# A change to a kernel

A Trainium2 kernel in Tile for eight cores. Each change is traced through the code before it is run; then its result is given, and at the end why.

## The inputs

From the reference program:

~~~python
D_MODEL = 2048
BATCH = 1
SEQ = 512
DEPTH = 1
MEM_LEN = 256
ROPE_THETA = 500000.0
EPS = 1e-6
Q_BLOCK = 128
NEG = -1e30
NSA_HEADS = 16
NSA_KV_HEADS = 4
NSA_HPG = NSA_HEADS // NSA_KV_HEADS
NSA_DK = 96
NSA_DV = 64
NSA_ROT = NSA_DK // 4
CMP_BLOCK = 32
CMP_STRIDE = 16
SEL_BLOCK = 64
SEL_TOPK = 16
WINDOW = 512
MLA_HEADS = 16
MLA_NOPE = 64
MLA_ROPE = 32
MLA_DV = 64
MLA_Q_RANK = 512
MLA_KV_RANK = 256
XA_HEADS = 4
XA_DIM = 128
D_FF = 4 * D_MODEL
SPLITS = (NSA_HEADS * NSA_DK,
          NSA_KV_HEADS * NSA_DK, NSA_KV_HEADS * NSA_DV,
          NSA_KV_HEADS * NSA_DK, NSA_KV_HEADS * NSA_DV,
          NSA_KV_HEADS * NSA_DK, NSA_KV_HEADS * NSA_DV,
          NSA_HEADS * 3,
          MLA_Q_RANK, MLA_KV_RANK, MLA_ROPE,
          D_MODEL, D_MODEL)
D_IN = (NSA_HEADS * NSA_DK + 3 * NSA_KV_HEADS * (NSA_DK + NSA_DV) + NSA_HEADS * 3
        + MLA_Q_RANK + MLA_KV_RANK + MLA_ROPE + 2 * D_MODEL)
kernel_name = 'hybrid_nsa_mla_gated_block'
~~~

The reference program's inputs, by name, type and shape, before any split over the cores:

~~~text
x: bfloat16 [1, 512, 2048]
mem: bfloat16 [1, 256, 2048]
g_mix: bfloat16 [1, 2048]
w_in: bfloat16 [1, 2048, 8400]
cmp_pos_k: bfloat16 [1, 32, 96]
cmp_w1_k: bfloat16 [1, 3072, 96]
cmp_w2_k: bfloat16 [1, 96, 96]
cmp_pos_v: bfloat16 [1, 32, 64]
cmp_w1_v: bfloat16 [1, 2048, 64]
cmp_w2_v: bfloat16 [1, 64, 64]
mla_g_q: bfloat16 [1, 512]
mla_w_uq: bfloat16 [1, 512, 1536]
mla_g_kv: bfloat16 [1, 256]
mla_w_uk: bfloat16 [1, 256, 1024]
mla_w_uv: bfloat16 [1, 256, 1024]
w_o_nsa: bfloat16 [1, 1024, 2048]
w_o_mla: bfloat16 [1, 1024, 2048]
w_out: bfloat16 [1, 2048, 2048]
g_xattn: bfloat16 [1, 2048]
g_mem: bfloat16 [1, 2048]
xa_wq: bfloat16 [1, 2048, 512]
xa_wkv: bfloat16 [1, 2048, 1024]
xa_wo: bfloat16 [1, 512, 2048]
g_mlp: bfloat16 [1, 2048]
w_ff1: bfloat16 [1, 2048, 8192]
w_ff2: bfloat16 [1, 8192, 2048]
g_final: bfloat16 [2048]
~~~

## The kernel

This version passes the check below. Parts that the changes do not touch are left out, as marked.

~~~python
import numpy as np
import ml_dtypes
import concourse.bass as bass
from concourse import mybir
BF = mybir.dt.bfloat16
HF = mybir.dt.float16
F32 = mybir.dt.float32
AF = mybir.ActivationFunctionType
ALU = mybir.AluOpType
AX = mybir.AxisListType
C8 = ("core_a", "core_b", "hbm")
EPS = 1e-6
NEG = -1e30
D = 2048
def input_shard_spec():
    return {
        "w_o_nsa": (None, None, C8),
        "w_o_mla": (None, None, C8),
        "w_out": (None, None, C8),
        "xa_wq": (None, C8, None),
        "xa_wo": (None, None, C8),
        "mla_w_uq": (None, None, C8),
# ... lines 23 to 36 left out
    for tt in range(4):
# ... lines 38 to 47 left out
    def rope(dim):
        inv = (1.0 / (np.float32(500000.0) ** (np.arange(0, dim, 2, dtype=np.float32) / np.float32(dim)))).astype(np.float32)
        ang = np.arange(512, dtype=np.float32)[:, None] * inv[None, :]
        c, s = np.cos(ang), np.sin(ang)
        cc = np.concatenate([c, c], 1).reshape(4, 128, dim).transpose(1, 0, 2)
        ss = np.concatenate([-s, s], 1).reshape(4, 128, dim).transpose(1, 0, 2)
        return cc.reshape(128, -1), ss.reshape(128, -1)
# ... lines 55 to 60 left out
class _Driver:
    def __init__(self, slots):
        self.eng = dict(PE=0.0, ACT=0.0, DVE=0.0, POOL=0.0, SP=0.0)
        self.dma = 2.0
        self.ev = {}
        self.free = {k: [0.0] * n for k, n in slots.items()}
        self.gens = []
        self.n = 0
        self.base = 0.0
        self.end = 0.0
        self.rels = []
        self.sets = []
    def op(self, e, cost):
        t = max(self.eng[e], self.base)
        self.eng[e] = t + cost
        self.end = max(self.end, t + cost)
    def rel(self, r):
        self.rels.append(r)
    def set(self, e):
        self.sets.append((e, None))
    def transfer(self, e, us, lat):
        self.dma = max(self.dma, self.end + 0.5) + us
        self.sets.append((e, self.dma + lat))
    def spawn(self, name, prio, g):
        self.n += 1
        it = dict(name=name, prio=prio, g=g, t=self.end, n=self.n, held=0)
        try:
            it["need"] = next(g)
        except StopIteration:
            return
        self.gens.append(it)
    def lighter(self):
        return "DVE" if self.eng["DVE"] < self.eng["ACT"] else "ACT"
# ... lines 94 to 129 left out
def _n(ap):
    n = 1
    for d in ap.shape[1:]:
        n *= d
    return n
class _Eng:
    def __init__(self, k, eng, name):
        self.k, self.eng, self.name = k, eng, name
# ... lines 138 to 156 left out
def kernel(tc, ins, outs):
    nc = tc.nc
    V, S, T, SY = nc.vector, nc.scalar, nc.tensor, nc.sync
# ... lines 160 to 167 left out
    with st:
        P_ = st.enter_context(tc.sbuf_pool(name="persist", bufs=1))
        W1 = st.enter_context(tc.sbuf_pool(name="work1", bufs=1))
        W2 = st.enter_context(tc.sbuf_pool(name="work2", bufs=2))
        SM = st.enter_context(tc.sbuf_pool(name="small", bufs=4))
# ... lines 173 to 178 left out
        SC = 96.0 ** -0.5
        def acc():
            return psA.tile([128, 512], F32, tag="acc", name="acc")
        def accS():
            return psS.tile([128, 512], F32, tag="s", name="s")
        def fil():
            return psF.tile([128, 512], F32, tag="f", name="f")
        def as16(t, dt=HF):
            return t[:].bitcast(dt)
        def tps(dt=HF):
            return psT.tile([128, 1024], dt, tag="tp", name="tp")
        def sub(t, off, shape, dt=HF, p=128):
            n = 1
            for d in shape:
                n *= d
            e = 2 if dt == F32 else 1
            v = t[0:p, off // 2:off // 2 + n * e]
            if dt != HF:
                v = v.bitcast(dt)
            if len(shape) > 1:
                names = [f"a{i}" for i in range(len(shape))]
                v = v.rearrange("p (" + " ".join(names) + ") -> p " + " ".join(names), **dict(zip(names, shape)))
            return v
        o_all = [P_.tile([128, 8, 2, 256], HF, name=f"oall{h}") for h in range(2)]
        mx_all = [P_.tile([128, 8, 2, 256], HF, name=f"mxall{h}") for h in range(2)]
        h2_all = [P_.tile([128, 8, 516], BF, name=f"h2all{h}") for h in range(2)]
        rs_rcv = [P_.tile([128, 2, 256], BF, name=f"rsrcv{h}") for h in range(2)]
        of = [t[:].rearrange("p a b c -> p (a b c)") for t in o_all]
# ... lines 207 to 216 left out
        KB = 1024
        R0 = P_.tile([128, 8192], HF, name="R0")
        R1 = P_.tile([128, 16384], HF, name="R1")
        R2 = P_.tile([128, 8192], HF, name="R2")
        R3 = P_.tile([128, 8608], HF, name="R3")
        hT = P_.tile([128, 2, 512], F32, name="hT")
# ... lines 223 to 226 left out
        w_om = sub(R0, 4 * KB, [8, 256], BF)
        w_out = sub(R0, 8 * KB, [16, 256], BF)
        xh = sub(R1, 0, [16, 512])
        wg = sub(R1, 16 * KB, [16, 512], BF)
        memt = [sub(R1, 16 * KB, [2048]), hT[:].rearrange("p a b -> p (a b)").bitcast(HF)]
        memT = sub(R1, 20 * KB, [16, 128])
        wkv = sub(R1, 24 * KB, [16, 256], BF)
        wf1 = sub(R1, 0, [16, 1024], BF)
        a1a = sub(R3, 0, [16, 346], BF)
        a1q = sub(R3, 11072, [16, 192], BF)
# ... lines 237 to 239 left out
        w_xo = sub(R3, 12 * KB, [4, 256], BF)
        xT = sub(R3, 14 * KB, [2, 512], BF)
        o = [0]
        def r2(shape, dt=HF, p=128):
            n = (4 if dt == F32 else 2)
            for d in shape:
                n *= d
            off = o[0]
            o[0] += (n + 31) // 32 * 32
            return sub(R2, off, shape, dt, p)
        cT = [r2([6, 256]) for e in range(2)]
        krf = r2([2, 1, 32], F32)
# ... lines 252 to 255 left out
        qmn = r2([2, 2, 2, 96])
        wf2a = sub(R2, 0, [4, 2048], BF)
        cb = P_.tile([128, bft.shape[1]], BF, name="cb")
        cf = P_.tile([128, ft.shape[1]], F32, name="cf")
# ... lines 260 to 271 left out
        identh = P_.tile([128, 128], HF, name="identh")
        sg = P_.tile([128, 4, 512], HF, name="sg")
        sgt = sg[:].rearrange("p a b -> p (a b)")
        kvs = [sub(sgt, h * 960, [2, 240]) for h in range(2)]
        cgs = [sub(sgt, 1920 + h * 848, [2, 106], F32) for h in range(2)]
        qk = P_.tile([128, 4096], HF, name="qk")
# ... lines 278 to 281 left out
        mxs_ = [P_.tile([128, 516], HF, name=f"mxs{h}") for h in range(2)]
        mxs = [t[:, 0:512].rearrange("p (a b) -> p a b", a=2) for t in mxs_]
        h2s = [t[:].bitcast(BF) for t in mxs_]
        oT = [P_.tile([128, 2, 256], HF, name=f"oT{h}") for h in range(2)]
        rss = P_.tile([128, 2, 256], BF, name="rss")
        kx = P_.tile([128, 256], HF, name="kx")
        vx = P_.tile([128, 2, 128], HF, name="vx")
        gF = P_.tile([128, 256], F32, name="gF")
        gfin = P_.tile([8, 256], BF, name="gfin")
        r2s = P_.tile([128, 4], F32, name="r2s")
        gT = P_.tile([128, 48], F32, name="gT")
        rp = P_.tile([128, 4], F32, name="rp")
        E1s = ExitStack()
        E1 = E1s.enter_context(tc.sbuf_pool(name="early", bufs=1))
        E2 = E1s.enter_context(tc.sbuf_pool(name="early2", bufs=2))
        x = ins["x"][0]
        win = ins["w_in"][0]
        def wcols(off, n):
            return win[:, bass.ds(off, n)].rearrange("(k p) c -> p k c", p=128)
        all_recv = [t[:] for t in o_all + mx_all + h2_all + rs_rcv]
        cc = st.enter_context(tc.collective(replica_groups=[list(range(8))], shared_outs=all_recv, sems=30))
        sems = list(cc.sems)
        def rows(ap):
            return ap.rearrange("(k p) -> k p", p=128)
        g42 = E1.tile([48, 128], BF, name="g42")
        gB = E1.tile([128, 768], BF, name="gB")
        w_uq = E1.tile([128, 4, 192], BF, name="w_uq")
        w_uk = E1.tile([128, 2, 128], BF, name="w_uk")
        w_uv = E1.tile([128, 2, 128], BF, name="w_uv")
        w2k = E1.tile([96, 96], BF, name="w2k")
        w2v = E1.tile([64, 64], BF, name="w2v")
        pk = E1.tile([32, 96], BF, name="pk")
        pv = E1.tile([32, 64], BF, name="pv")
        xo = E1.tile([128, 4, 256], BF, name="xo")
        onesf = E1.tile([128, 128], F32, name="onesf")
        rb = E1.tile([128, 512], F32, name="rb")
        qT = E1.tile([96, 2, 512], HF, name="qT")
        kT = E1.tile([96, 2, 512], HF, name="kT")
        vv = E1.tile([128, 4, 3, 64], HF, name="vv")
        vm = E1.tile([128, 4, 128], HF, name="vm")
        kp = E1.tile([96, 2, 512], HF, name="kp")
        vp = E1.tile([64, 2, 512], HF, name="vp")
        gsg = E1.tile([128, 4, 2, 3], F32, name="gsg")
        posT = E1.tile([96, 64], F32, name="posT")
        kccT = E1.tile([96, 31], HF, name="kccT")
        vcc = [E1.tile([16, 64], HF, name=f"vcc{h}") for h in range(2)]
        K = _Driver(dict(A=2, S=2, T=2, O=1, F=1, P=2, PT=2, FS=2, FO=2, U=1, H=1, Q=2, G=2, XR=2))
        TT, VV, SS = T, V, S
        T, V, S = _Eng(K, TT, "PE"), _Eng(K, VV, "DVE"), _Eng(K, SS, "ACT")
        def st_(eng, ev=(), acq=()):
            return (eng, (ev,) if isinstance(ev, str) else tuple(ev), tuple(acq))
        def ld(out, in_, ev=None, us=0.5):
            K.op("SP", 0.06)
            K.dma = max(K.dma, K.end) + us
            if ev:
                K.sets.append((ev, K.dma + 2.0))
            return SY.dma_start(out=out, in_=in_)
        def send(ev, us, dst, src, acq, **kw):
            s = sems.pop(0)
            K.op("POOL", 0.5)
            cc.remote_dma_broadcast_einops(dst, src, remote_sem=s, **kw)
            cc.wait_inc(s, 16, acquire=[acq])
            K.transfer(ev, us, 1.5)
        def kxc(ap, p=128):
            return ap.rearrange("(k p) c -> p k c", p=p)
        def loads0():
            yield st_("SP")
            ld(xt[0], x[0:128, :], "x0", 1.6)
            ld(cb[:], bfd[:], "cb", 0.6)
            ld(g42[0:16, :], rows(ins["g_mix"][0]), "g", 0.05)
            ld(xt[1], x[128:256, :], "x1", 1.6)
            ld(a1a[:, :, 0:240], wcols(pid * 240 + 1536, 240), None, 5.5)
            ld(xt[2], x[256:384, :], "x2", 1.6)
            ld(a1a[:, :, 240:346], wcols(pid * 106 + 3456, 106), "a1", 2.5)
            ld(xt[3], x[384:512, :], "x3", 1.6)
            ld(g42[16:32, :], rows(ins["g_mem"][0]), None, 0.05)
            ld(g42[32:34, :], rows(ins["g_xattn"][0]), None, 0.05)
            ld(g42[34:36, :], rows(ins["g_mlp"][0]), None, 0.05)
            ld(pk[:], ins["cmp_pos_k"][0], None, 0.05)
            ld(pv[:], ins["cmp_pos_v"][0], "misc", 0.05)
            ld(a1q, wcols(pid * 192, 192), "a1q", 4.4)
            ld(cf[:], fd[:], None, 0.9)
            ld(gB[:, 0:512], ins["mla_g_q"][:, :].to_broadcast([128, 512]), None, 0.4)
            ld(gB[:, 512:768], ins["mla_g_kv"][:, :].to_broadcast([128, 256]), "cf", 0.3)
            ld(w_uq[:], kxc(ins["mla_w_uq"][0]), None, 1.1)
            ld(w_uk[:], kxc(ins["mla_w_uk"][0]), None, 0.4)
            ld(w_uv[:], kxc(ins["mla_w_uv"][0]), "wu", 0.4)
            wkvd = ins["xa_wkv"][0]
            ld(memt[0].bitcast(BF), ins["mem"][0, 0:128, :], "mem0", 1.6)
            ld(wkv[:, :, 0:128], kxc(wkvd[:, bass.ds(grp * 128, 128)]), None, 2.9)
            ld(wkv[:, :, 128:256], kxc(wkvd[:, bass.ds(grp * 128 + 512, 128)]), "wkv", 2.9)
            yield st_("SP", ("xh00", "xh01", "xh02", "xh03"))
            ld(memt[1].bitcast(BF), ins["mem"][0, 128:256, :], "mem1", 1.6)
            ld(w2k[:], ins["cmp_w2_k"][0], None, 0.1)
            ld(w2v[:], ins["cmp_w2_v"][0], "w2", 0.1)
            ld(xo[:], x[:, bass.ds(pid * 256, 256)].rearrange("(t p) c -> p t c", p=128), "xo", 0.8)
            ld(gfin[:], ins["g_final"].rearrange("(c f) -> c f", c=8), "gfin", 0.05)
            yield st_("SP", ("a10", "a11", "a12", "a13"))
            ld(w1k, ins["cmp_w1_k"][0].rearrange("(j d) c -> d j c", d=96), None, 2.5)
            ld(w1v, ins["cmp_w1_v"][0].rearrange("(j d) c -> d j c", d=64), "w1", 1.8)
            yield st_("SP", ("q0", "q1", "q2", "q3"))
            ld(w_on, kxc(ins["w_o_nsa"][0]), None, 1.6)
            ld(w_om, kxc(ins["w_o_mla"][0]), "wo", 1.6)
            ld(w_out, kxc(ins["w_out"][0]), "wout", 3.2)
            ld(w_xq, kxc(ins["xa_wq"][0]), None, 0.8)
            ld(w_xo, kxc(ins["xa_wo"][0]), "wx", 0.8)
        def loads1():
            yield st_("SP", ("memkv",))
            ld(wg[:, :, 0:256], wcols(pid * 256 + 4304, 256), None, 3.2)
            ld(wg[:, :, 256:512], wcols(pid * 256 + 6352, 256), "wg", 3.2)
        def loads2():
            yield st_("SP", ("gates",))
            for i in range(8):
                ld(wf1[:, i * 2:(i + 1) * 2, :], kxc(ins["w_ff1"][0][i * 256:(i + 1) * 256, :]), f"wf1{i}", 1.6)
                yield st_("SP", (f"wf1{i}",))
        def loads3():
            yield st_("SP", ("mk1", "mq2", "mq3"))
            w2d = ins["w_ff2"][0]
            for i in range(4):
                ld(wf2a[:, i:i + 1, :], kxc(w2d[i * 128:(i + 1) * 128, :]), f"wf2{i}", 1.6)
                yield st_("SP", (f"wf2{i}",))
            yield st_("SP", ("late",))
            for i in range(4):
                ld(late["wf2b"][:, i:i + 1, :], kxc(w2d[512 + i * 128:640 + i * 128, :]), f"wf2{i + 4}", 1.6)
                yield st_("SP", (f"wf2{i + 4}",))
        late = {}
        I32 = mybir.dt.int32
        def consts():
            yield st_("DVE", "cb")
            V.tensor_copy(identh[:], ident)
            V.memset(onesf[:], 1.0)
            K.set("identh")
            yield st_("PE", "g", "F")
            tp = as16(fil(), BF)
            T.transpose(tp[:, 0:16], g42[0:16, :], ident[0:16, 0:16])
            yield st_("DVE")
            V.tensor_copy(gT[:, 0:16], tp[:, 0:16])
            K.rel("F")
            K.set("gT")
            yield st_("PE", "misc", "F")
            tp = as16(fil(), BF)
            T.transpose(tp[0:96, 0:32], pk[:], ident[0:32, 0:32])
            T.transpose(tp[0:64, 32:64], pv[:], ident[0:32, 0:32])
            T.transpose(tp[:, 64:100], g42[0:36, :], ident[0:36, 0:36])
            yield st_("DVE")
            V.tensor_copy(posT[:, 0:32], tp[0:96, 0:32])
            V.tensor_copy(posT[0:64, 32:64], tp[0:64, 32:64])
            V.tensor_copy(gT[:, 16:36], tp[:, 80:100])
            K.rel("F")
            K.set("posT")
        def rope(x3, c3, s3, half, shape):
            ta = E2.tile(shape, F32, tag="ropea", name="ropea")
            tb = E2.tile(shape, F32, tag="ropeb", name="ropeb")
            V.tensor_tensor(ta[:], x3, c3, ALU.mult)
            V.tensor_tensor(tb[:, :, :, 0:half], x3[:, :, :, half:2 * half], s3[:, :, :, 0:half], ALU.mult)
            V.tensor_tensor(tb[:, :, :, half:2 * half], x3[:, :, :, 0:half], s3[:, :, :, half:2 * half], ALU.mult)
            V.tensor_tensor(x3, ta[:], tb[:], ALU.add)
        def rsqrt(v, n):
            y = SM.tile([128, n], F32, tag=f"rsy{n}", name="rsy")
            a = SM.tile([128, n], F32, tag=f"rsa{n}", name="rsa")
# ... lines 442 to 452 left out
        def x_rows(h):
            ss = SM.tile([128, 2], F32, tag="ss2", name="ss")
# ... lines 455 to 457 left out
            v = SM.tile([128, 2], F32, tag="v2", name="v")
            yy = SM.tile([128, 2], F32, tag="yy2", name="yy")
            a = SM.tile([128, 2], F32, tag="aa2", name="aa")
            p2 = SM.tile([128, 2], F32, tag="p2", name="p2")
            ip = SM.tile([128, 2], F32, tag="ip2", name="ip2")
# ... lines 463 to 486 left out
            yield st_("DVE")
            V.tensor_tensor(rp[:, 2 * h:2 * h + 2], yy[:], ip[:], ALU.mult)
            K.set(f"rp{2 * h}")
            K.set(f"rp{2 * h + 1}")
        def x_stage(h, b):
            hs = slice(h * 256, (h + 1) * 256)
            yield st_("PE", (f"xs{2 * h}", "gT"), "T")
            tp = tps(BF)
# ... lines 495 to 501 left out
            for k in range(4):
                kk_ = b * 4 + k
                S.activation(xh[:, kk_, hs], tp[:, k * 256:(k + 1) * 256], AF.Identity, scale=gT[:, kk_:kk_ + 1])
            K.set(f"xh{h}{b}")
            yield st_("DVE")
            for k in range(4):
                kk_ = b * 4 + k
                V.scalar_tensor_tensor(xl[:, kk_, hs], tp[:, k * 256:(k + 1) * 256], gT[:, kk_:kk_ + 1], xh[:, kk_, hs], ALU.mult, ALU.subtract)
            K.rel("T")
            K.set(f"xl{h}{b}")
        def a1_stage(h, t):
            tt = 2 * h + t
            ps = None
            for e, xx in enumerate((xh, xl)):
                for b in range(4):
                    yield st_("PE", ("a1", f"x{'hl'[e]}{h}{b}"), "S" if ps is None else "")
                    if ps is None:
                        ps = accS()
                    for k in range(b * 4, b * 4 + 4):
                        T.matmul(ps[:, 0:346], xx[:, k, tt * 128:(tt + 1) * 128], a1a[:, k, :], start=(k + e == 0), stop=(k + e == 16))
            yield st_("ACT", f"rp{tt}")
            S.activation(cgs[h][:, t, :], ps[:, 240:346], AF.Identity, scale=rp[:, tt:tt + 1])
            S.activation(kvs[h][:, t, :], ps[:, 0:240], AF.Identity, scale=rp[:, tt:tt + 1])
            K.rel("S")
            K.set(f"a1{tt}")
        def a1_send(h):
            yield st_("POOL", (f"a1{2 * h}", f"a1{2 * h + 1}"))
            send(f"cg{h}", 2.6, cg_all[h], cgs[h], cg_all[h], repeat="R p t c -> S p t R c")
            yield st_("POOL")
            send(f"kv{h}", 2.8, kv_all[h], kvs[h], kv_all[h], repeat="R p t c -> S p t R c")
        def q_stage(h, t):
# ... lines 533 to 543 left out
            qn = E2.tile([128, 1, 2, 96], F32, tag="qn", name="qn")
# ... lines 545 to 549 left out
            qn16 = W2.tile([128, 2, 96], HF, tag="sqb", name="qn16")
# ... lines 551 to 557 left out
            (V.tensor_copy if K.lighter() == "DVE" else S.copy)(qT[:, :, tt * 128:(tt + 1) * 128], tp[0:96, 0:256].rearrange("p (h c) -> p h c", h=2))
# ... lines 559 to 561 left out
        def mla_head(h):
            cv = cg_all[h].rearrange("p t r c -> p t (r c)")
            yield st_("ACT", (f"cg{h}",) + (("mk0", "mq0", "mq1") if h else ()), ("U",))
            ssq = SM.tile([128, 2, 2], F32, tag="ssq", name="ssq")
            rq = P_.tile([128, 2, 2], F32, name=f"rq{h}")
# ... lines 567 to 580 left out
        def mla_kr(h):
            cv = cg_all[h].rearrange("p t r c -> p t (r c)")
            yield st_("DVE", (f"cg{h}", "cf") + (("c0", "c1") if h else ()))
            V.memset(krn[:, :, :, 0:64], 0.0)
            V.tensor_copy(krf[:, :, 0, :], cv[:, :, 816:848])
            rope(krf[:], cbt[:, 2 * h:2 * h + 2, :].unsqueeze(2), sbt[:, 2 * h:2 * h + 2, :].unsqueeze(2), 16, [128, 2, 1, 32])
            V.tensor_copy(krn[:, 0, :, 64:96], krf[:, :, 0, :])
            V.tensor_tensor(krn[:, 1, :, 64:96], krf[:, :, 0, :], krn[:, 0, :, 64:96], ALU.subtract)
            K.set(f"krn{h}")
# ... lines 590 to 656 left out
            (V.tensor_copy if K.lighter() == "DVE" else S.copy)(qmTa[:, :, :, tt * 128:(tt + 1) * 128], tp[0:96, 0:512].rearrange("p (e h c) -> p e h c", e=2, h=2))
            K.rel("A")
            K.set(f"mq{tt}")
        def nsa_prep(h):
            kvv = kv_all[h].rearrange("p t r c -> p t (r c)")
            yield st_("DVE", (f"kv{h}", "cf"))
            kk = E2.tile([128, 2, 3, 96], HF, tag="kk", name="kk")
# ... lines 664 to 689 left out
        def compress(h, which):
# ... lines 691 to 700 left out
            xs = E2.tile([96, 16], F32, tag="gx", name="gx")
            uu = E2.tile([96, 16], F32, tag="gu", name="gu")
            g = E2.tile([96, 16], HF, tag="gg", name="gg")
# ... lines 704 to 729 left out
        def unit(tt, hh, kind):
            nk = tt + 1
            h = tt // 2
            qs_ = slice(tt * 128, (tt + 1) * 128)
            if kind == 2:
                terms = [(qmT[0][:, hh, qs_], kmT[0][:, hh, :]), (qmT[1][:, hh, qs_], kmT[0][:, hh, :]), (qmT[0][:, hh, qs_], kmT[1][:, hh, :])]
# ... lines 736 to 745 left out
            nm = SM.tile([128, 1], F32, tag="nm", name="nm")
            V.tensor_reduce(nm[:], s[:, 0:nk * 128], AX.X, ALU.max, negate=True)
            yield st_("ACT", (), "P")
            p = E2.tile([128, 512], HF, tag="p", name="p")
# ... lines 750 to 754 left out
            for k in range(nk):
                T.transpose(tp[:, k * 128:(k + 1) * 128], p[:, k * 128:(k + 1) * 128], identh[:])
            K.rel("P")
            yield st_("ANY", (), ("PT",))
            pt = E2.tile([128, 512], HF, tag="pt", name="pt")
            (V.tensor_copy if K.lighter() == "DVE" else S.copy)(pt[:, 0:nk * 128], tp[:, 0:nk * 128])
# ... lines 761 to 763 left out
            for k in range(nk):
                v = vm[:, k, hh * 64:(hh + 1) * 64] if kind == 2 else vv[:, k, kind + 1, :]
                T.matmul(o, pt[:, k * 128:(k + 1) * 128], v, start=(k == 0), stop=(k == nk - 1))
            K.rel("PT")
            left[tt] -= 1
            if left[tt] == 0:
                K.set(f"units{tt}")
        def cmp_unit(tt, hh):
# ... lines 772 to 778 left out
            nm = SM.tile([128, 1], F32, tag="nm", name="nm")
            V.tensor_reduce(nm[:], s[:, 0:nb], AX.X, ALU.max, negate=True)
            yield st_("ACT", (), "P")
            p = E2.tile([128, 512], HF, tag="p", name="p")
# ... lines 783 to 785 left out
            tp = tps()
            T.transpose(tp[0:15, 0:128], p[:, 0:15], identh[:])
            if tt >= 2:
                T.transpose(tp[0:16, 128:256], p[:, 15:31], identh[:])
            K.rel("P")
            yield st_("DVE", (), ("PT",))
            pt = E2.tile([128, 512], HF, tag="pt", name="pt")
            V.tensor_copy(pt[0:15, 0:128], tp[0:15, 0:128])
# ... lines 794 to 798 left out
            if tt >= 2:
                T.matmul(ops_[tt][:, 0, hh, :], pt[0:16, 128:256], vcc[1][:], start=False, stop=True)
            K.rel("PT")
            left[tt] -= 1
            if left[tt] == 0:
                K.set(f"units{tt}")
        def attention(tt, prio):
            h, t = tt // 2, tt % 2
            yield st_("DVE", (f"mk{h}",) + ((f"started{tt - 1}",) if tt else ()), "O")
            sums[tt] = P_.tile([128, 4, 2], F32, name=f"sums{tt}")
            ops_[tt] = psO.tile([128, 4, 2, 64], F32, tag="o", name="o")
            left[tt] = 8
            K.set(f"O{tt}")
            K.set(f"started{tt}")
            for kind in (2, 0, 1):
                for hh in range(2):
                    K.spawn(f"att{tt}", prio, unit(tt, hh, kind))
            for hh in range(2):
                K.spawn(f"att{tt}", prio, cmp_unit(tt, hh))
            yield st_("DVE", (f"units{tt}", f"gsg{h}"))
            rs = SM.tile([128, 4, 2], F32, tag="rsum", name="rsum")
            V.reciprocal(rs[:], sums[tt][:])
            for hh in range(2):
                g = gsg[:, tt, hh, :]
                gt = SM.tile([128, 3], F32, tag="gt", name="gt")
                V.tensor_scalar(gt[:], g, 0.5, 0.5, ALU.mult, ALU.add)
                V.tensor_tensor(rs[:, 0:3, hh], rs[:, 0:3, hh], gt[:], ALU.mult)
            if tt == 0:
                V.tensor_scalar(rs[:, 0, :], rs[:, 0, :], valid, None, ALU.mult)
            tmp = W1.tile([128, 4, 128], F32, tag="otmp", name="otmp")
            V.tensor_tensor(tmp[:].rearrange("p k (h c) -> p k h c", h=2), ops_[tt][:], rs[:].unsqueeze(3).to_broadcast([128, 4, 2, 64]), ALU.mult)
            K.rel("O")
            yield st_("DVE")
            on = E2.tile([128, 2, 128], HF, tag="on", name="on")
            V.tensor_tensor(tmp[:, 0, :], tmp[:, 0, :], tmp[:, 1, :], ALU.add)
            V.tensor_tensor(on[:, 0, :], tmp[:, 0, :], tmp[:, 2, :], ALU.add)
            V.tensor_copy(on[:, 1, :], tmp[:, 3, :])
            yield st_("PE", (), "T")
            tp = tps()
            for i in range(2):
                T.transpose(tp[:, i * 128:(i + 1) * 128], on[:, i, :], identh[:])
            yield st_("ACT")
            S.copy(oT[h][:, :, t * 128:(t + 1) * 128], tp[:, 0:256].rearrange("p (i c) -> p i c", i=2))
            K.rel("T")
            K.set(f"att{tt}")
            if t:
                yield st_("POOL", (f"att{tt - 1}",))
                send(f"o{h}", 2.9, o_all[h][:], oT[h][:], o_all[h][:], repeat="R p i c -> S p R i c")
        def gates():
            for tt in range(4):
                yield st_("DVE", (f"rp{tt}", "identh", "a12", "a13"))
                dg = W1.tile([128, 128], F32, tag="gz", name="diag")
                V.tensor_scalar(dg[:], ident, rp[:, tt:tt + 1], None, ALU.mult)
                yield st_("PE", (), "F")
                ps = fil()
                T.matmul(ps[:, 0:128], onesf[:], dg[:], start=True, stop=True)
                yield st_("ACT")
                S.copy(rb[:, tt * 128:(tt + 1) * 128], ps[:, 0:128])
                K.rel("F")
            for m in range(4):
                ps = None
                for b in range(8):
                    yield st_("PE", ["wg", "a12", "a13"] + [f"xh{i}{j}" for i in range(2) for j in range(4)], "" if b else "F")
                    if ps is None:
                        ps = fil()
                    for k in range(b * 2, b * 2 + 2):
                        T.matmul(ps[:], wg[:, k, m * 128:(m + 1) * 128], xh[:, k, :], start=(k == 0), stop=(k == 15))
                yield st_("DVE")
                gz = W1.tile([128, 512], F32, tag="gz", name="gz")
                V.tensor_tensor(gz[:], ps[:], rb[:], ALU.mult)
                K.rel("F")
                yield st_("ACT", ("kv0", "kv1"))
                S.activation(sg[:, m, :], gz[:], AF.Tanh, scale=0.5)
            K.set("sg")
            yield st_("PE", ("xo", "q0", "q1", "q2", "q3", "a12", "a13"), "F")
            K.set("gates")
            tp = as16(fil(), BF)
            for m in range(2):
                for t in range(4):
                    T.transpose(tp[:, m * 512 + t * 128:m * 512 + (t + 1) * 128], xo[:, t, m * 128:(m + 1) * 128], ident)
            yield st_("DVE")
            V.tensor_copy(xT, tp.rearrange("p (m c) -> p m c", m=2))
            K.rel("F")
            K.set("xT")
        def memory():
            for m in range(2):
                yield st_("ACT", (f"mem{m}",))
                ss = SM.tile([128, 1], F32, tag="ss", name="ss")
                S.activation(memT.rearrange("p k c -> p (k c)"), memt[m].bitcast(BF), AF.Square, accum_out=ss[:])
                yield st_("DVE")
                r = SM.tile([128, 1], F32, tag="rs", name="rs")
                V.tensor_scalar(r[:], ss[:], D * EPS, None, ALU.add)
                rsqrt(r[:], 1)
                V.tensor_scalar(memt[m], memt[m].bitcast(BF), r[:], float(D) ** 0.5, ALU.mult, ALU.mult)
                for b in range(2):
                    yield st_("PE", ("posT", "identh"), "F")
                    tp = as16(fil())
                    tv = tp.rearrange("p (k c) -> p k c", k=8)
                    for k in range(8):
                        T.transpose(tv[:, k, :], memt[m][:, (b * 8 + k) * 128:(b * 8 + k + 1) * 128], identh[:])
                    yield st_("DVE")
                    V.tensor_tensor(memT[:, b * 8:b * 8 + 8, :], tv,
                                    gT[:, 16 + b * 8:24 + b * 8].unsqueeze(2).to_broadcast([128, 8, 128]), ALU.mult)
                    K.rel("F")
                yield st_("PE", "wkv", "F")
                ps = fil()
                for k in range(16):
                    T.matmul(ps[:, 0:128], wkv[:, k, 0:128], memT[:, k, :], start=(k == 0), stop=(k == 15))
                yield st_("PE")
                for k in range(16):
                    T.matmul(ps[:, 128:256], memT[:, k, :], wkv[:, k, 128:256], start=(k == 0), stop=(k == 15))
                yield st_("ANY")
                cp = V.tensor_copy if K.lighter() == "DVE" else S.copy
                cp(kx[:, m * 128:(m + 1) * 128], ps[:, 0:128])
                cp(vx[:, m, :], ps[:, 128:256])
                K.rel("F")
            K.set("memkv")
            K.set("kx")
            yield st_("PE", "gfin", "F")
            ps = fil()
            T.matmul(ps[:, 0:256], sel8, gfin[:], start=True, stop=True)
            yield st_("ANY")
            V.tensor_copy(gF[:], ps[:, 0:256])
            K.rel("F")
        def partial_ss(src, dst, t1):
            sq = W2.tile([128, 2, 256], BF, tag="sqb", name="sq")
            S.activation(sq[:], src, AF.Square)
            for t in range(2):
                for m in range(2):
                    T.matmul(dst[:, t:t + 1], sq[:, m, t * 128:(t + 1) * 128], ones1, start=(m == 0), stop=(m == 1))
        def tail(h):
            hs = slice(h * 256, (h + 1) * 256)
            for m in range(2):
                ps = None
                for ab, w in ((0, w_on), (1, w_om)):
                    yield st_("PE", ("wo", f"o{h}", "sg"), "" if ab else "A")
                    if ps is None:
                        ps = acc()
                    for r in range(8):
                        T.matmul(ps[:, ab * 256:(ab + 1) * 256], w[:, r, m * 128:(m + 1) * 128], o_all[h][:, r, ab, :], start=(r == 0), stop=(r == 7))
                yield st_("DVE", (), "H")
                tt_ = W1.tile([128, 512], F32, tag="t1", name="t1")
                t1, t2 = tt_[:, 0:256], tt_[:, 256:512]
                V.scalar_tensor_tensor(t1, sg[:, m, hs], 1.0, ps[:, 0:256], ALU.add, ALU.mult)
                V.scalar_tensor_tensor(t2, sg[:, 2 + m, hs], 1.0, ps[:, 256:512], ALU.add, ALU.mult)
                V.tensor_tensor(mxs[h][:, m, :], t1, t2, ALU.add)
                K.rel("A")
                K.rel("H")
            yield st_("POOL")
            send(f"mx{h}", 2.9, mx_all[h][:], mxs[h], mx_all[h][:], repeat="R p i c -> S p R i c")
            ps = None
            for m in range(2):
                yield st_("PE", (f"mx{h}", "wout", "xT"), "" if m else "A")
                if ps is None:
                    ps = acc()
                for k in range(16):
                    T.matmul(ps[:, m * 256:(m + 1) * 256], w_out[:, k, m * 128:(m + 1) * 128], mx_all[h][:, k // 2, k % 2, :], start=(k == 0), stop=(k == 15))
            yield st_("DVE", (), "H")
            V.scalar_tensor_tensor(hT[:, :, hs], ps[:].rearrange("p (m c) -> p m c", m=2), 0.5, xT[:, :, hs], ALU.mult, ALU.add)
            hgf = W1.tile([128, 2, 256], F32, tag="t1", name="hgf")
            hg = W1.tile([128, 2, 2, 256], BF, tag="hg", name="hg")
            for m in range(2):
                V.tensor_scalar(hgf[:, m, :], hT[:, m, hs], gT[:, 32 + m:33 + m], None, ALU.mult)
            K.rel("A")
            yield st_("ACT", (), "Q")
            S.copy(hg[:, 0], hgf[:])
            sq = W2.tile([128, 2, 256], BF, tag="sqb", name="sq")
            S.activation(sq[:], hT[:, :, hs], AF.Square)
            yield st_("DVE")
            V.tensor_tensor(hg[:, 1], hgf[:], hg[:, 0], ALU.subtract)
            yield st_("PE", (), "A")
            pss = acc()
            for t in range(2):
                for m in range(2):
                    T.matmul(pss[:, t:t + 1], sq[:, m, t * 128:(t + 1) * 128], ones1, start=(m == 0), stop=(m == 1))
            K.rel("Q")
            yield st_("DVE", ("kv0", "kv1", "kT1", "kp1"))
            V.tensor_copy(qs[h][:, :, 128].rearrange("p (d q) -> p d q", q=2), pss[:, 0:2].unsqueeze(1).to_broadcast([128, 4, 2]))
            K.rel("A")
            for i in range(2):
                yield st_("PE", "wx", "A")
                ps = acc()
                for j in range(2):
                    hd = 2 * i + j
# ... lines 983 to 988 left out
            K.rel("H")
            yield st_("POOL")
            send(f"qr{h}", 1.5, q_rcv[h], qs[h], q_rcv[h], rearrange="R p S c -> S p R c")
            yield st_("DVE", (f"qr{h}",))
            qf = SM.tile([128, 129], F32, tag="qf", name="qf")
            V.tensor_reduce(qf[:], q_rcv[h].rearrange("p r c -> p c r"), AX.X, ALU.add)
            ss = qf[:, 128:129]
            qx = SM.tile([128, 2, 128], BF, tag="qx", name="qx")
# ... lines 997 to 999 left out
            yield st_("PE", "kx", "F")
            s = fil()
            for e in range(2):
                T.matmul(s[:, 0:256], qx[:, e, :], kx[:], start=(e == 0), stop=(e == 1))
            rx = SM.tile([128, 1], F32, tag="rx", name="rx")
# ... lines 1005 to 1007 left out
            nm = SM.tile([128, 1], F32, tag="nmx", name="nm")
# ... lines 1009 to 1011 left out
            p = W2.tile([128, 256], HF, tag="sqb", name="px")
            sm = SM.tile([128, 1], F32, tag="smx", name="smx")
            S.activation(p[:], s[:, 0:256], AF.Exp, bias=nm[:], scale=rx[:], accum_out=sm[:])
            yield st_("DVE")
            V.reciprocal(sm[:], sm[:])
            V.tensor_scalar(p[:], p[:], sm[:], None, ALU.mult)
            K.rel("F")
            yield st_("PE", (), "F")
            tp = as16(fil())
            for m in range(2):
                T.transpose(tp[:, m * 128:(m + 1) * 128], p[:, m * 128:(m + 1) * 128], identh[:])
            K.rel("Q")
            yield st_("DVE", (), "Q")
            pt = W2.tile([128, 256], HF, tag="sqb", name="ptx")
            V.tensor_copy(pt[:], tp[:, 0:256])
            K.rel("F")
            yield st_("PE", (), "F")
            ps = fil()
            for m in range(2):
                T.matmul(ps[:, 0:128], vx[:, m, :], pt[:, m * 128:(m + 1) * 128], start=(m == 0), stop=(m == 1))
# ... lines 1032 to 1034 left out
            K.rel("F")
            yield st_("POOL")
            send(f"ox{h}", 0.8, ox_all[h], oxs[h], ox_all[h], repeat="R p c -> S p R c")
            yield st_("PE", (f"ox{h}", "wx"), "A")
            ps = acc()
            for m in range(2):
                for k in range(4):
                    T.matmul(ps[:, m * 256:(m + 1) * 256], w_xo[:, k, m * 128:(m + 1) * 128],
                             ox_all[h][:, 2 * k:2 * k + 2, :].rearrange("p q c -> p (q c)"), start=(k == 0), stop=(k == 3))
            yield st_("DVE", (), "Q")
            V.tensor_tensor(hT[:, :, hs], ps[:].rearrange("p (m c) -> p m c", m=2), hT[:, :, hs], ALU.add)
            for m in range(2):
                V.tensor_scalar(h2s[h][:, m * 256:(m + 1) * 256], hT[:, m, hs], gT[:, 34 + m:35 + m], None, ALU.mult)
            K.rel("A")
            sq = W2.tile([128, 2, 256], BF, tag="sqb", name="sq")
            S.activation(sq[:], hT[:, :, hs], AF.Square)
            yield st_("PE", (), "A")
            pss = acc()
            for t in range(2):
                for m in range(2):
# ... lines 1055 to 1057 left out
            hl = W2.tile([128, 2, 2], BF, tag="hl", name="hl")
# ... lines 1059 to 1061 left out
            K.rel("A")
            yield st_("POOL")
            send(f"h2{h}", 2.9, h2_all[h][:], h2s[h], h2_all[h][:], repeat="R p c -> S p R c")
            yield st_("ACT", (), "Q")
            hb = W2.tile([128, 2, 256], BF, tag="sqb", name="hb")
            S.copy(hb[:], hT[:, :, hs])
            yield st_("PE", (), "A")
            tp = as16(acc(), BF)
            for t in range(2):
                for m in range(2):
# ... lines 1072 to 1075 left out
            K.rel("A")
            send(f"rs{h}", 0.4, rs_rcv[h][:], rss[:], rs_rcv[h][:], rearrange="R (S a) t c -> S (R a) t c", sizes={"a": 16})
        def open_late():
            yield st_("DVE", ("att0", "att1", "att2", "att3", "xT", "kx"))
            E1s.close()
            L = st.enter_context(tc.sbuf_pool(name="late", bufs=1))
            L2 = st.enter_context(tc.sbuf_pool(name="late2", bufs=2))
            late.update(L=L, L2=L2, wf2b=L.tile([128, 4, 2048], BF, name="wf2b"))
            K.set("late")
        y = sub(qk, 0, [8, 512], BF)
        def ff1(h):
            hs = slice(h * 256, (h + 1) * 256)
            yield st_("DVE", f"h2{h}")
            ssr = SM.tile([128, 2], F32, tag="ssr", name="ssr")
# ... lines 1090 to 1092 left out
            for f in range(8):
                ps = None
                for b in range(4):
                    yield st_("PE", ["att3"] + [f"wf1{i}" for i in range(8)], "" if b else "S")
                    if ps is None:
                        ps = accS()
                    for k in range(b * 4, b * 4 + 4):
                        T.matmul(ps[:, 0:256], wf1[:, k, f * 128:(f + 1) * 128], h2_all[h][:, k // 2, (k % 2) * 256:(k % 2 + 1) * 256], start=(k == 0), stop=(k == 15))
                yield st_("DVE")
                rl = late["L2"].tile([128, 256], BF, tag="rl", name="rl") if "L2" in late else W2.tile([128, 256], BF, tag="sqb", name="rl")
                S.activation(rl[:], ps[:, 0:256], AF.Relu)
                V.tensor_tensor(y[:, f, hs], rl[:], rl[:], ALU.mult)
                K.rel("S")
            K.set(f"y{h}")
        def ff2(tt):
            yield st_("ACT", (f"y{tt // 2}", "late"), ("FS",))
            fs = late["L2"].tile([128, D], BF, tag="fs", name="fs")
            for c in range(4):
                ps = None
                for b in range(2):
                    yield st_("PE", [f"wf2{i}" for i in range(8)], "" if b else "T")
                    if ps is None:
                        ps = tps()[:].bitcast(F32)
                    for f in range(b * 4, b * 4 + 4):
                        T.matmul(ps, y[:, f, tt * 128:(tt + 1) * 128], (late["wf2b"] if b else wf2a)[:, f % 4, c * 512:(c + 1) * 512], start=(f == 0), stop=(f == 7))
                yield st_("ANY")
                if K.lighter() == "DVE":
                    V.tensor_scalar(fs[:, c * 512:(c + 1) * 512], ps, r2s[:, tt:tt + 1], None, ALU.mult)
                else:
                    S.activation(fs[:, c * 512:(c + 1) * 512], ps, AF.Identity, scale=r2s[:, tt:tt + 1])
                K.rel("T")
            yield st_("POOL")
            send(f"ff{tt}", 1.5, ff_rcv[tt], fs[:], ff_rcv[tt], rearrange="R (S a) c -> S (R a) c", sizes={"a": 16})
            K.rel("FS")
        def final(tt):
            h, t = tt // 2, tt % 2
            yield st_("PE", (f"ff{tt}", f"rs{h}"), ("A", "FO"))
            ps = acc()
            T.matmul(ps[:, 0:256], ident, rs_rcv[h][:, t, :], start=True, stop=False)
            for c in range(8):
                T.matmul(ps[:, 0:256], wsel[:, 112 - 16 * c:240 - 16 * c], ff_rcv[tt][:, c * 256:(c + 1) * 256], start=False, stop=(c == 7))
            yield st_("ACT")
            junk = late["L"].tile([128, 256], BF, tag="junkf", name="junkf")
            ss = SM.tile([128, 1], F32, tag="ssf", name="ssf")
# ... lines 1137 to 1140 left out
            rf = SM.tile([128, 1], F32, tag="rf", name="rf")
            V.tensor_scalar(rf[:], ps[:, 256:257], 1.0 / D, EPS, ALU.mult, ALU.add)
            rsqrt(rf[:], 1)
            fo = late["L2"].tile([128, 256], BF, tag="fo", name="fo")
            V.scalar_tensor_tensor(fo[:], ps[:, 0:256], rf[:], gF[:], ALU.mult, ALU.mult)
            K.rel("A")
            yield st_("POOL")
            send(f"fin{tt}", 1.5, fin[tt], fo[:], fin[tt], repeat="R p f -> S p R f")
            K.rel("FO")
            yield st_("SP", f"fin{tt}")
            for c in range(8):
                ld(out[0, tt * 128:(tt + 1) * 128, c * 256:(c + 1) * 256].rearrange("(r a) f -> a r f", a=16),
# ... lines 1153 to 1167 left out
            K.spawn(f"mla{h}", pr, mla_kr(h))
            K.spawn(f"mla{h}", pr, mla_head(h))
            for t in range(2):
                K.spawn(f"mla{h}", pr, mla_c(h, t))
            K.spawn(f"mla{h}", pr, mla_k(h))
            for t in range(2):
                K.spawn(f"mla{h}", pr, mla_q(h, t))
            K.spawn(f"cmp{h}", pr, compress(h, "k"))
            K.spawn(f"cmp{h}", pr, compress(h, "v"))
        for tt in range(4):
            K.spawn(f"q{tt}", -1, q_stage(tt // 2, tt % 2))
        K.spawn("attn0", -2, attention(0, -2))
        K.spawn("attn1", -2, attention(1, -2))
        K.spawn("attn2", 2, attention(2, 2))
        K.spawn("attn3", 3, attention(3, 3))
        K.spawn("gates", 1, gates())
        K.spawn("memory", -3, memory())
        K.spawn("tail0", -4, tail(0))
        K.spawn("tail1", 1, tail(1))
        K.spawn("late", 3, open_late())
        K.spawn("ff10", 14, ff1(0))
        K.spawn("ff11", 16, ff1(1))
        for tt in range(4):
            K.spawn(f"ff2{tt}", 15 + tt // 2, ff2(tt))
            K.spawn(f"fin{tt}", 5, final(tt))
        ET = mybir.EngineType
        with tc.manual_schedule(engines={ET.PE, ET.Activation, ET.DVE, ET.Pool, ET.SP}):
            K.run(nc)
~~~

## The check

Each version is built for the chip and then run in the instruction-level simulator with its race detector on. The run must end, and the outputs must be finite and agree with the reference within bounds. A version can fail by a data race, a semaphore race, a deadlock, NaN or inf, wrong values, a read of memory that it has not written, or a refusal by the build. The simulator fills memory that was never written with NaN and refuses most reads of bytes that still belong to an earlier tile. Tile gives a tile its slot at its first write; tiles of one tag take their slots in the order in which the code first writes them, while other ready work may be reordered; a deadlock over slots is found when the kernel is built.

## Change 1, to the kernel above

~~~diff
--- before.py
+++ after.py
@@ -325,17 +325,17 @@
         posT = E1.tile([96, 64], F32, name="posT")
         kccT = E1.tile([96, 31], HF, name="kccT")
         vcc = [E1.tile([16, 64], HF, name=f"vcc{h}") for h in range(2)]
-        K = _Driver(dict(A=2, S=2, T=2, O=1, F=1, P=2, PT=2, FS=2, FO=2, U=1, H=1, Q=2, G=2, XR=2))
+        K = _Driver(dict(Z=1, A=2, S=2, T=2, O=1, F=1, P=2, PT=2, FS=2, FO=2, U=1, H=1, Q=2, G=2, XR=2))
         TT, VV, SS = T, V, S
         T, V, S = _Eng(K, TT, "PE"), _Eng(K, VV, "DVE"), _Eng(K, SS, "ACT")
         def st_(eng, ev=(), acq=()):
             return (eng, (ev,) if isinstance(ev, str) else tuple(ev), tuple(acq))
-        def ld(out, in_, ev=None, us=0.5):
-            K.op("SP", 0.06)
+        def ld(out, in_, ev=None, us=0.5, q=None):
+            K.op("SP" if q is None else "ACT", 0.06)
             K.dma = max(K.dma, K.end) + us
             if ev:
                 K.sets.append((ev, K.dma + 2.0))
-            return SY.dma_start(out=out, in_=in_)
+            return (SY if q is None else nc.scalar).dma_start(out=out, in_=in_)
         def send(ev, us, dst, src, acq, **kw):
             s = sems.pop(0)
             K.op("POOL", 0.5)
@@ -390,20 +390,20 @@
             ld(wg[:, :, 0:256], wcols(pid * 256 + 4304, 256), None, 3.2)
             ld(wg[:, :, 256:512], wcols(pid * 256 + 6352, 256), "wg", 3.2)
         def loads2():
-            yield st_("SP", ("gates",))
+            yield st_("ACT", ("sg0", "sg1"))
             for i in range(8):
-                ld(wf1[:, i * 2:(i + 1) * 2, :], kxc(ins["w_ff1"][0][i * 256:(i + 1) * 256, :]), f"wf1{i}", 1.6)
-                yield st_("SP", (f"wf1{i}",))
+                ld(wf1[:, i * 2:(i + 1) * 2, :], kxc(ins["w_ff1"][0][i * 256:(i + 1) * 256, :]), f"wf1{i}", 1.6, S)
+                yield st_("ACT", (f"wf1{i}",))
         def loads3():
-            yield st_("SP", ("mk1", "mq2", "mq3"))
+            yield st_("ACT", ("mk1", "mq2", "mq3"))
             w2d = ins["w_ff2"][0]
             for i in range(4):
-                ld(wf2a[:, i:i + 1, :], kxc(w2d[i * 128:(i + 1) * 128, :]), f"wf2{i}", 1.6)
-                yield st_("SP", (f"wf2{i}",))
-            yield st_("SP", ("late",))
+                ld(wf2a[:, i:i + 1, :], kxc(w2d[i * 128:(i + 1) * 128, :]), f"wf2{i}", 1.6, S)
+                yield st_("ACT", (f"wf2{i}",))
+            yield st_("ACT", ("late",))
             for i in range(4):
-                ld(late["wf2b"][:, i:i + 1, :], kxc(w2d[512 + i * 128:640 + i * 128, :]), f"wf2{i + 4}", 1.6)
-                yield st_("SP", (f"wf2{i + 4}",))
+                ld(late["wf2b"][:, i:i + 1, :], kxc(w2d[512 + i * 128:640 + i * 128, :]), f"wf2{i + 4}", 1.6, S)
+                yield st_("ACT", (f"wf2{i + 4}",))
         late = {}
         I32 = mybir.dt.int32
         def consts():
@@ -844,34 +844,39 @@
             if t:
                 yield st_("POOL", (f"att{tt - 1}",))
                 send(f"o{h}", 2.9, o_all[h][:], oT[h][:], o_all[h][:], repeat="R p i c -> S p R i c")
-        def gates():
-            for tt in range(4):
-                yield st_("DVE", (f"rp{tt}", "identh", "a12", "a13"))
+        def gates(h):
+            hs = slice(h * 256, (h + 1) * 256)
+            for tt in range(2 * h, 2 * h + 2):
+                yield st_("DVE", (f"rp{tt}", "identh", "a12", "a13"), "Z")
                 dg = W1.tile([128, 128], F32, tag="gz", name="diag")
                 V.tensor_scalar(dg[:], ident, rp[:, tt:tt + 1], None, ALU.mult)
                 yield st_("PE", (), "F")
                 ps = fil()
                 T.matmul(ps[:, 0:128], onesf[:], dg[:], start=True, stop=True)
+                K.rel("Z")
                 yield st_("ACT")
                 S.copy(rb[:, tt * 128:(tt + 1) * 128], ps[:, 0:128])
                 K.rel("F")
-            for m in range(4):
+            for mm in range(2):
                 ps = None
-                for b in range(8):
-                    yield st_("PE", ["wg", "a12", "a13"] + [f"xh{i}{j}" for i in range(2) for j in range(4)], "" if b else "F")
-                    if ps is None:
-                        ps = fil()
-                    for k in range(b * 2, b * 2 + 2):
-                        T.matmul(ps[:], wg[:, k, m * 128:(m + 1) * 128], xh[:, k, :], start=(k == 0), stop=(k == 15))
-                yield st_("DVE")
-                gz = W1.tile([128, 512], F32, tag="gz", name="gz")
-                V.tensor_tensor(gz[:], ps[:], rb[:], ALU.mult)
+                for m in (2 * mm, 2 * mm + 1):
+                    for b in range(4):
+                        yield st_("PE", ["wg", "a12", "a13"] + [f"xh{h}{j}" for j in range(4)], "" if ps is not None else "F")
+                        if ps is None:
+                            ps = fil()
+                        for k in range(b * 4, b * 4 + 4):
+                            T.matmul(ps[:, (m % 2) * 256:(m % 2 + 1) * 256], wg[:, k, m * 128:(m + 1) * 128], xh[:, k, hs], start=(k == 0), stop=(k == 15))
+                yield st_("DVE", (), "Z")
+                gz = W1.tile([128, 2, 256], F32, tag="gz", name="gz")
+                V.tensor_tensor(gz[:], ps[:].rearrange("p (m c) -> p m c", m=2), rb[:, hs].unsqueeze(1).to_broadcast([128, 2, 256]), ALU.mult)
                 K.rel("F")
                 yield st_("ACT", ("kv0", "kv1"))
-                S.activation(sg[:, m, :], gz[:], AF.Tanh, scale=0.5)
-            K.set("sg")
+                S.activation(sg[:, 2 * mm:2 * mm + 2, hs], gz[:], AF.Tanh, scale=0.5)
+                K.rel("Z")
+                if mm:
+                    K.set(f"sg{h}")
+        def xrows_t():
             yield st_("PE", ("xo", "q0", "q1", "q2", "q3", "a12", "a13"), "F")
-            K.set("gates")
             tp = as16(fil(), BF)
             for m in range(2):
                 for t in range(4):
@@ -931,12 +936,12 @@
             for m in range(2):
                 ps = None
                 for ab, w in ((0, w_on), (1, w_om)):
-                    yield st_("PE", ("wo", f"o{h}", "sg"), "" if ab else "A")
+                    yield st_("PE", ("wo", f"o{h}"), "" if ab else "A")
                     if ps is None:
                         ps = acc()
                     for r in range(8):
                         T.matmul(ps[:, ab * 256:(ab + 1) * 256], w[:, r, m * 128:(m + 1) * 128], o_all[h][:, r, ab, :], start=(r == 0), stop=(r == 7))
-                yield st_("DVE", (), "H")
+                yield st_("DVE", (f"sg{h}",), "H")
                 tt_ = W1.tile([128, 512], F32, tag="t1", name="t1")
                 t1, t2 = tt_[:, 0:256], tt_[:, 256:512]
                 V.scalar_tensor_tensor(t1, sg[:, m, hs], 1.0, ps[:, 0:256], ALU.add, ALU.mult)
@@ -944,15 +949,17 @@
                 V.tensor_tensor(mxs[h][:, m, :], t1, t2, ALU.add)
                 K.rel("A")
                 K.rel("H")
-            yield st_("POOL")
-            send(f"mx{h}", 2.9, mx_all[h][:], mxs[h], mx_all[h][:], repeat="R p i c -> S p R i c")
+                yield st_("POOL")
+                send(f"mx{h}{m}", 1.5, mx_all[h][:, :, m, :], mxs[h][:, m, :], mx_all[h][:, :, m, :], repeat="R p c -> S p R c")
             ps = None
             for m in range(2):
-                yield st_("PE", (f"mx{h}", "wout", "xT"), "" if m else "A")
-                if ps is None:
-                    ps = acc()
-                for k in range(16):
-                    T.matmul(ps[:, m * 256:(m + 1) * 256], w_out[:, k, m * 128:(m + 1) * 128], mx_all[h][:, k // 2, k % 2, :], start=(k == 0), stop=(k == 15))
+                for kk in range(2):
+                    yield st_("PE", (f"mx{h}{kk}", "wout", "xT"), "" if m + kk else "A")
+                    if ps is None:
+                        ps = acc()
+                    for r in range(8):
+                        k = 2 * r + kk
+                        T.matmul(ps[:, m * 256:(m + 1) * 256], w_out[:, k, m * 128:(m + 1) * 128], mx_all[h][:, r, kk, :], start=(r + kk == 0), stop=(r + kk == 8))
             yield st_("DVE", (), "H")
             V.scalar_tensor_tensor(hT[:, :, hs], ps[:].rearrange("p (m c) -> p m c", m=2), 0.5, xT[:, :, hs], ALU.mult, ALU.add)
             hgf = W1.tile([128, 2, 256], F32, tag="t1", name="hgf")
@@ -1180,7 +1187,9 @@
         K.spawn("attn1", -2, attention(1, -2))
         K.spawn("attn2", 2, attention(2, 2))
         K.spawn("attn3", 3, attention(3, 3))
-        K.spawn("gates", 1, gates())
+        K.spawn("gates0", 0, gates(0))
+        K.spawn("xT", 0, xrows_t())
+        K.spawn("gates1", 3, gates(1))
         K.spawn("memory", -3, memory())
         K.spawn("tail0", -4, tail(0))
         K.spawn("tail1", 1, tail(1))
~~~

### Trace

1. Hunks in order.
 - Driver slots gain `Z=1`.
 - `ld` gains `q`; a non-None value issues from `nc.scalar` and charges ACT.
 - `loads2` and `loads3` move to ACT. `loads2` waits for `sg0`, `sg1` in place of `gates`. They fill `wf1` (all of R1), `wf2a` (R2) and `wf2b`.
 - `gates` becomes `gates(h)` over 256 columns, touching `rb`, tag "gz", `fil()` and `sg`. The xT transpose becomes `xrows_t`.
 - `tail`: the wait on sg moves from PE to DVE and becomes `sg{h}`. The mx send splits into two per h, and the w_out loop is reordered by parity.
 - Spawns: gates0 at 0, xT at 0, gates1 at 3.

2. `ld(..., 1.6, S)`: S is the `_Eng` wrapper, but it is only tested against None, and the call is `nc.scalar.dma_start`. These are plain copies with no cast; the Trainium skill's DMA page lets ACT issue them as HWDGE. Could such a load block ACT for ever? Each load is emitted after the steps it waits on (`sg0`, `sg1`, or `mk1`, `mq2`, `mq3`, and for `wf2b` also `late`), so those accesses stand earlier in the emitted order. No back edge appears.

3. `wf1` overwrites R1: xh occupies bytes 0–16383 and wg 16384–32767. Who still reads them? wg: both gates' matmuls precede `sg0`/`sg1`. xh: gates waits `a12` and `a13`. The q stages were covered by `gates`, which waited q0..q3; `sg0`/`sg1` do not name them. The body of q_stage is partly left out. q runs at priority -1 with a1q loaded early. gates1 is at priority 3 and needs `wg`, whose loads follow `memkv` and take 6.4 µs by the driver. The explicit edge is lost, but the modelled order strongly puts the q stages first.

4. gates matmuls: `ps[:, (m % 2) * 256:(m % 2 + 1) * 256]`. For mm=0, m=0: b=0..3 covers k=0..15, start at 0, stop at 15, into columns 0–255. Then m=1 starts into 256–511. Its start clears the bits of the whole bank, but group m=0 has already issued its last matmul, and clearing touches bits, not data. mm=1 does m=2,3 the same way. Size is 512 fp32, one bank. The `gz` multiply has one PSUM input and one SBUF input, both [128,2,256]. `rb[:, hs]` is written by tt=2h and 2h+1 of the same generator. The values agree with the old formula.

5. Tag "gz" has one buffer shared by diag and gz of two generators. Diag takes Z and releases after its matmul is emitted; gz releases after the Tanh is emitted. No tile is requested while an emitted reader of the previous one is missing.

6. Do Z and F (each 1) form a cycle? Diag holds Z and wants F. The gz step holds F and wants Z. If gates0 sits in its wg matmuls holding F while gates1 has just taken Z for a diag, neither moves. When can that be? Both diag phases need only rp, `identh`, `a12`, `a13`; gates0's matmuls need `wg`. That arrives only after `memkv` plus two 3.2 µs loads plus 2 µs of event latency. The two generators have four short diag trips to share in that window, with F otherwise used by steps such as those of memory and `xrows_t`, whose holds end. The selection rule in `run` is left out, so this remains a possible deadlock, not a certain one. The reverse case needs gates1 to overtake gates0, which priorities 3 against 0 discourage.

7. `sg` overlays kvs (bytes 0–1919 of each partition) and cgs (1920–3615). Both halves write it only after `yield st_("ACT", ("kv0", "kv1"))`. The cg sends precede the kv sends of the same h on POOL, and the old gating was identical.

8. `xrows_t` writes xT at R3 bytes 14336–16383, inside a1q (11072–17215). It still waits q0..q3, so the a1q readers precede. `xo` is waited by name.

9. hT also holds memt[1]. Formerly `xT` implied wg and hence memkv. Does tail now write hT too early? Its hT write follows `mx{h}0` and `mx{h}1`, which follow `sg{h}`, which needs `wg`, loaded after `memkv`. Ordered still.

10. `open_late` closes the early pool after att0..att3, `xT`, `kx`. `rb` and `onesf` live there. Formerly `xT` came after all gates; now xrows_t is separate, so nothing printed forces gates1 to finish before the close. att3 has the same priority 3, but its units are spawned only once attention(3) starts, after mk1. It must then run eight units, normalise, transpose and copy. gates1 needs only wg, xh and kv events and is 32 matmuls of 256 columns, 2 DVE passes and 2 Tanh beyond its diags. In the modelled schedule it should be done well before. A real gap in ordering, met only if gates1 is starved.

11. tail holds an A slot while waiting for `sg{h}`. gates uses F and Z, never A, and the other A slot can be held by tail1, which needs o1. Both held at once still wait only on gates. No cycle.

12. Split sends: `mx_all[h][:, :, m, :]` is [128,8,256], source [128,256], the pattern matching the ox send. Semaphores popped: cg, kv, o, qr, ox, h2, rs give 14, mx 4, ff 4, fin 4, making 26 of 30 among visible sends. Each send owns its semaphore. The receive aliases are partly in left-out lines (cg_all, kv_all, q_rcv); the send still follows `o{h}` from every peer as before.

13. w_out loop: m=0, kk=0, r=0 gives k=0 and start. kk=0, r=7 sums to 7, no stop; kk=1, r=0 sums to 1, no start; kk=1, r=7 sums to 8, stop. k=2r+kk pairs with `mx_all[h][:, r, kk, :]`, covering k=0..15 once. m=1 follows in the other half of the bank after m=0 has ended. PE waits for `mx{h}0` before the kk=0 matmuls of each half and for `mx{h}1` before the kk=1 matmuls.

14. Weighing: arithmetic, bank use, semaphore count and tags close. Three schedule-dependent holes remain: the lost edge from the q stages to `wf1` (step 3), the Z/F crossing (D) and the early close of `rb`/`onesf` against gates1 (G). The last two need gates1 to lag far behind its data. The riskiest new access is gates1's use of `rb` and `onesf`; no event closes it, only its early readiness at `yield st_("DVE", (f"rp{tt}", "identh", "a12", "a13"), "Z")` against att3's long chain. The forecast is a pass, with a deadlock as the nearest alternative.

Verdict before the run: it passes the check (chance of passing: 62 in 100).

### Result

The version passed the check.

## Why change 1 passed

A near version deadlocked:

~~~text
concourse.bass_interp.DeadlockException: Deadlock detected!
Tile diag_831 (needed by I-832, InstTensorScalarPtr from kernel.py::155) is waiting for a slot of tag 'gz' of pool 'work1' (bufs=1); all of that tag's slots are held by diag_828.
If the tiles on a line above must be live at the same time, raise bufs= for their tag or give some of them another tag.
Core 0, ins I-841, InstTensorCopy from kernel.py::155 deadlocked waiting for instruction I-832, InstTensorScalarPtr from kernel.py::155 to start in instruction I-841
Core 0, ins I-842, InstTensorCopy from kernel.py::155 deadlocked waiting for instruction I-841, InstTensorCopy from kernel.py::155 to start in instruction I-842
[cut]
~~~

From that version to this one:

~~~diff
--- before.py
+++ after.py
@@ -326,5 +326,5 @@
         kccT = E1.tile([96, 31], HF, name="kccT")
         vcc = [E1.tile([16, 64], HF, name=f"vcc{h}") for h in range(2)]
-        K = _Driver(dict(A=2, S=2, T=2, O=1, F=1, P=2, PT=2, FS=2, FO=2, U=1, H=1, Q=2, G=2, XR=2))
+        K = _Driver(dict(Z=1, A=2, S=2, T=2, O=1, F=1, P=2, PT=2, FS=2, FO=2, U=1, H=1, Q=2, G=2, XR=2))
         TT, VV, SS = T, V, S
         T, V, S = _Eng(K, TT, "PE"), _Eng(K, VV, "DVE"), _Eng(K, SS, "ACT")
@@ -848,5 +848,5 @@
             hs = slice(h * 256, (h + 1) * 256)
             for tt in range(2 * h, 2 * h + 2):
-                yield st_("DVE", (f"rp{tt}", "identh", "a12", "a13"))
+                yield st_("DVE", (f"rp{tt}", "identh", "a12", "a13"), "Z")
                 dg = W1.tile([128, 128], F32, tag="gz", name="diag")
                 V.tensor_scalar(dg[:], ident, rp[:, tt:tt + 1], None, ALU.mult)
@@ -854,4 +854,5 @@
                 ps = fil()
                 T.matmul(ps[:, 0:128], onesf[:], dg[:], start=True, stop=True)
+                K.rel("Z")
                 yield st_("ACT")
                 S.copy(rb[:, tt * 128:(tt + 1) * 128], ps[:, 0:128])
@@ -866,5 +867,5 @@
                         for k in range(b * 4, b * 4 + 4):
                             T.matmul(ps[:, (m % 2) * 256:(m % 2 + 1) * 256], wg[:, k, m * 128:(m + 1) * 128], xh[:, k, hs], start=(k == 0), stop=(k == 15))
-                yield st_("DVE")
+                yield st_("DVE", (), "Z")
                 gz = W1.tile([128, 2, 256], F32, tag="gz", name="gz")
                 V.tensor_tensor(gz[:], ps[:].rearrange("p (m c) -> p m c", m=2), rb[:, hs].unsqueeze(1).to_broadcast([128, 2, 256]), ALU.mult)
@@ -872,4 +873,5 @@
                 yield st_("ACT", ("kv0", "kv1"))
                 S.activation(sg[:, 2 * mm:2 * mm + 2, hs], gz[:], AF.Tanh, scale=0.5)
+                K.rel("Z")
                 if mm:
                     K.set(f"sg{h}")
~~~

The place most likely to break was tag "gz" of pool work1, which has `bufs=1`. Splitting `gates()` into `gates(0)` and `gates(1)` lets two generators request tiles of that tag in interleaved emission. The rule comes from the check's text and the message: tiles of one tag are first written in code order, and a tile gets its slot only when the previous holder's readers are done.

In the near version nothing stopped a second diag from being emitted before the `T.matmul(ps[:, 0:128], onesf[:], dg[:], ...)` that reads the first. The message shows the result: diag_831 waits for the slot, held by diag_828, and later DVE copies I-841 and I-842 wait behind I-832. Likely the first diag's matmul came later in PE's fixed order, behind work that needed those copies; the cut text does not name it.

The passing version takes "Z" (one unit) at the step that requests diag or gz, and calls `K.rel("Z")` only after emitting the reader: the matmul for diag, the Tanh for gz. So each earlier tile's reader is emitted before the next tile's first write. The old single generator needed no token, because its own sequence emitted each reader first.

On a chip. No chip run of this version is shown, and a pass in the simulator leaves that open.

The trace in hindsight. Step 5 decided it: "No tile is requested while an emitted reader of the previous one is missing" is the property Z gives, though its wording should be a not-yet-emitted reader. Step 12 holds: "cg, kv, o, qr, ox, h2, rs give 14, mx 4, ff 4, fin 4, making 26 of 30" recounts to 14+4+4+4 = 26, so the number stands for the printed sends. Step 10 is false in one count: gates1 issues four values of m with sixteen matmuls each, so 64 matmuls of 256 columns beyond its diags, not 32; its point that no printed event orders gates1 before the close still stands. The pass settles, for this emission order, steps 6 and 10: the Z and F crossing did not lock, and closing the early pool did no harm. Step 6 rested on the left-out `run`, and steps 3 and 12 partly on left-out q_stage and receive aliases.

To carry over. When one generator is split into two that share a one-buffer tag under a fixed emission order, check that each tile's last reader is emitted before the next tile's first write, as a token held from the tile's request until that reader is emitted ensures.
